# A change to a kernel

A Trainium2 kernel in raw Bass. Each change is traced through the code before it is run; then its result is given, and at the end why.

## The inputs

From the reference program:

~~~python
D_MODEL = 1024
BATCH = 1
SEQ = 256
DEPTH = 2
DEC_BATCH = 8
DEC_SEQ = 8
PAST_LEN = 256
PAGE_SIZE = 128
N_RET_LAYERS = DEPTH // 2
N_MOBA_LAYERS = DEPTH - N_RET_LAYERS
RET_HEADS = 4
RET_DK = D_MODEL // RET_HEADS
RET_DV = 2 * RET_DK
RET_VW = RET_HEADS * RET_DV
RET_CHUNK = 128
ROPE_BASE = 10000.0
MOBA_HEADS = 8
MOBA_HD = D_MODEL // MOBA_HEADS
MOBA_W = MOBA_HEADS * MOBA_HD
MOBA_BLOCK = 256
MOBA_TOPK = 3
MOBA_Q_BLOCK = 64
REL_BUCKETS = 32
REL_MAX_DIST = 128
EPS = 1e-6
kernel_name = "yoco_retention_moba_step"
_drawn_inputs = setup_inputs
def setup_inputs(seed: int = 0) -> dict:
    key = jax.random.key(seed)
    ks = jax.random.split(key, 20)
    n_pages = PAST_LEN // PAGE_SIZE
    n_used = DEC_BATCH * n_pages
    n_phys = n_used + n_used // 4
    def nrm(k, shape, scale):
        return jax.random.normal(k, shape, jnp.float32) * scale
    def gain(k, shape):
        return 1.0 + 0.02 * jax.random.normal(k, shape, jnp.float32)
    ret_in_w = 2 * RET_HEADS * RET_DK + 2 * RET_VW
    return {
        "x_prompt": nrm(ks[0], (BATCH, SEQ, D_MODEL), 1.0),
        "x_sample": nrm(ks[1], (DEC_BATCH, DEC_SEQ, D_MODEL), 1.0),
        "state_ret": nrm(ks[2], (N_RET_LAYERS, DEC_BATCH, RET_HEADS, RET_DK, RET_DV), RET_DK ** -0.5),
        "cache_k": nrm(ks[3], (n_phys, PAGE_SIZE, MOBA_HEADS, MOBA_HD), 1.0),
        "cache_v": nrm(ks[4], (n_phys, PAGE_SIZE, MOBA_HEADS, MOBA_HD), 1.0),
        "page_table": jax.random.permutation(ks[5], n_phys)[:n_used].reshape(DEC_BATCH, n_pages).astype(jnp.int32),
        "ret_norm_w": gain(ks[6], (N_RET_LAYERS, D_MODEL)),
        "ret_w_in": nrm(ks[7], (N_RET_LAYERS, D_MODEL, ret_in_w), D_MODEL ** -0.5),
        "ret_gn_w": gain(ks[8], (N_RET_LAYERS, RET_HEADS, RET_DV)),
        "ret_w_out": nrm(ks[9], (N_RET_LAYERS, RET_VW, D_MODEL), RET_VW ** -0.5),
        "kv_norm_w": gain(ks[10], (D_MODEL,)),
        "w_kv": nrm(ks[11], (D_MODEL, 2 * MOBA_W), D_MODEL ** -0.5),
        "k_norm_w": gain(ks[12], (MOBA_HD,)),
        "moba_norm_w": gain(ks[13], (N_MOBA_LAYERS, D_MODEL)),
        "moba_w_in": nrm(ks[14], (N_MOBA_LAYERS, D_MODEL, 2 * MOBA_W), D_MODEL ** -0.5),
        "q_norm_w": gain(ks[15], (N_MOBA_LAYERS, MOBA_HD)),
        "moba_w_out": nrm(ks[16], (N_MOBA_LAYERS, MOBA_W, D_MODEL), MOBA_W ** -0.5),
        "rel_bias": nrm(ks[17], (REL_BUCKETS, MOBA_HEADS), 0.5),
    }
def setup_inputs(seed=0):
    import zlib
    import numpy as np
    out = dict(_drawn_inputs(seed))
    spreads = {}
    factors = {'ret_gn_w': 5.472,
     'kv_norm_w': 2.907,
     'k_norm_w': 3.073,
     'moba_norm_w': 8.0,
     'q_norm_w': 8.0}
    for name, (base, spread) in spreads.items():
        noise = np.random.default_rng([zlib.crc32(name.encode()), seed]).standard_normal(out[name].shape)
        drawn = base * np.exp(spread * noise) if base else spread * noise
        out[name] = __import__('jax').numpy.asarray(drawn.astype(out[name].dtype))
    for name, factor in factors.items():
        out[name] = (out[name] * factor).astype(out[name].dtype)
    return out
~~~

## The kernel

This version passes the check below. Parts that the changes do not touch are left out, as marked.

~~~python
import math
from contextlib import ExitStack
import numpy as np
import concourse.bass as bass
from concourse import mybir
F32 = mybir.dt.float32
F32R = mybir.dt.float32r
I32 = mybir.dt.int32
ALU = mybir.AluOpType
ACT = mybir.ActivationFunctionType
AX = mybir.AxisListType
P = 128
D = 1024
KT = D // P
TP, TS = 256, 64
T = TP + TS
NSEQ, NEW = 8, 8
RH, DK, DV = 4, 256, 512
MH, HD = 8, 128
PAST, PAGE = 256, 128
NPG = PAST // PAGE
EPS = 1e-6
MASKED = -1e30
BUCKETS, MAX_DIST = 32, 128
CW = 2048
RAW = 3
NST = 8
NCP = 4
FAR = PAST + NEW - 1
LINE = 392
TOK = [(0, P), (P, P), (TP, TS)]
FIRST_K = (2, 3, 0, 1, 4, 5, 6, 7)
PAIRED = ("rv", "mk", "mv", "mo")
TILES = {"rq": 2, "rk": 2, "rv": 3, "rg": 2, "ro": 2, "mq": 2, "mk": 3, "mv": 3, "mg": 2, "mo": 3}
LOG_DECAY = [math.log1p(-(2.0 ** (-5 - h))) for h in range(RH)]
C_COS, C_SIN = 0, T
C_DS = 2 * T
C_QD = C_DS + RH * TS
C_KDP = C_QD + RH * TS
C_KDS = C_KDP + 2 * RH
C_SB = C_KDS + RH
C_DT = C_SB
C_N = C_DT + RH * TP
def shape_constants():
    half = DK // 2
    inv = np.float32(10000.0) ** (-np.arange(half, dtype=np.float32) / half)
    pos = np.concatenate([np.arange(TP), PAST + np.tile(np.arange(NEW), NSEQ)]).astype(np.float32)
# ... lines 48 to 74 left out
    return c.astype(np.float32), eye.astype(np.float32), hot.astype(np.float32)
PS_BANKS = (3, 4, 5, 6)
def key_page(n):
    q, s, pg = n // 4, n % 4 // 2, n % 2
    return NPG * (4 * (q // 2) + 2 * s + q % 2) + pg
def sb_bank(pair):
    return (6, 3, 5, 5)[pair]
def xr_bank(n):
    return (3, 3, 3, 4, 3, 4)[n]
def tile_order(kind, a, b):
    return (2, 0, 1) if (kind, a, b) == ("mo", 1, 1) else tuple(range(TILES[kind]))
def make_schedule():
    chunks, steps, use, used = [], [], {}, [0] * 8
    def fill(bank, *key):
        use[(*key, bank)] = used[bank]
        used[bank] += 1
    tiles, tile_bank = [0], {}
    def chunk(kind, a, b, gaps):
        c = len(chunks)
        chunks.append((kind, a, b))
        steps.append(("CHUNK", c))
        paired, n = kind in PAIRED, TILES[kind]
        starts = {0: 0} if n == 3 else {0: 0, 1: 2}
        mids = {0: 1, 1: 2, 2: 3} if n == 3 else {0: 1, 1: 3}
        size = KT // 2 if paired else KT
        whole = c + 1 if paired and b == 0 else c
        for i in tile_order(kind, a, b):
            if i in starts:
                steps.append(("WS", c + 1, starts[i]))
            if whole == c and paired:
                at = tile_bank[c, i]
            else:
                at = tile_bank[whole, i] = tiles[0] % 3
                tiles[0] += 1
                fill(at, "TILE", whole, i)
            mid, end = gaps[i] if i < len(gaps) and isinstance(gaps[i], tuple) else ([], gaps[i] if i < len(gaps) else [])
            cut = size // 2 if mid else 0
            if mid:
                steps.append(("MM", c, i, at, 0, cut))
            if i in mids:
                steps.append(("WS", c + 1, mids[i]))
            for s in mid:
                add(*s)
            steps.append(("MM", c, i, at, cut, size))
            if whole == c:
                steps.append(("TILE", c, i, at))
            for s in end:
                add(*s)
        steps.append(("ENDCHUNK", c))
    banks = {"RP": (3,), "KT": (3, 4), "SC": (5,), "OP": (6, 7), "SF": (3, 4), "FX": (5,), "XC": (), "UP": (6, 7, 3, 4), "NA": (), "SS": (5,), "SR": (), "SG": (), "SM": (),
             "GNA": (), "US": (), "SH": (), "BT": (6,), "NORM": (7,), "QS": (), "QSS": (7,), "QR": (), "KP": (), "KS": (),
             "KX": (6, 7), "SN": (4,), "MB": (), "SE": (), "SA": (), "SD": (), "SB": (), "PV": (), "YC": (), "YT": (5,), "PG": (), "YA": (), "YB": (),
             "A": (3,), "B": (4,), "C": (6,), "W": (), "SQ": (), "NS": (), "RMS": (), "MP": (), "ME": (), "NB": (),
             "ST": (), "PN": (), "QT": (7,), "XR": ()}
    def add(*s):
        for b in banks[s[0]]:
            fill(b, *s)
        if s[0] == "XC" and s[2] == 0:
            fill(5, "UR", s[1])
        if s[0] == "KS" and s[1] % 2 == 0:
            for b in PS_BANKS:
                fill(b, "PS", s[1] // 2)
        if s[0] == "SB":
            fill(sb_bank(s[1]), *s)
        if s[0] == "XR":
            fill(xr_bank(s[1]), *s)
        if s == ("PV", 0):
            fill(7, "OSM")
        if s == ("NS",):
            fill(5, "NORM", 1)
        if s == ("QS", 0):
            fill(5, "QSS")
        steps.append(s)
    def states(h):
        return [[], [("XC", h, 0), ("XC", h, 1), ("UP", h, 0)], [("UP", h, 1)], [("UP", h, 2)], [("UP", h, 3)], [],
                [("FX", h), ("GNA", h), ("SG", h)], [("US", h)], [], ([("SS", h)], [("SR", h), ("SM", h)])]
# ... lines 151 to 162 left out
    def halves(g):
        return [(g[2 * n], g[2 * n + 1]) for n in range(len(g) // 2)]
    g = [[] for _ in range(32)]
    for at, step in ((0, ("XC", 3, 0)), (0, ("XC", 3, 1)), (1, ("SH", 2)), (4, ("FX", 3)), (4, ("GNA", 3)), (5, ("SG", 3)),
                     (6, ("SS", 3)), (8, ("SR", 3)), (9, ("SM", 3)), (11, ("SH", 3)), (13, ("UP", 3, 0)), (16, ("UP", 3, 1)),
                     (19, ("UP", 3, 2)), (22, ("UP", 3, 3)), (24, ("US", 3))):
# ... lines 169 to 179 left out
    mid = [[], [("RMS",), ("MP", 0), ("ME", 0)]] + [[("ME", n)] + ([("QS", 0)] if n == 5 else []) for n in range(1, MH - 1)]
# ... lines 181 to 183 left out
    end[6].append(("ST", 1))
    for n in range(1, MH):
        end[n].append(("MP", n))
    g = [(mid[n], end[n]) for n in range(MH)]
    for c in range(4):
        chunk("mq", c, 0, g[2 * c:2 * c + 2])
    g = [[] for _ in range(30)]
    g[0].append(("ME", 7))
    g[3] += [("QS", 1), ("QR",)]
    g[5].append(("QT",))
    for n, at in enumerate((0, 1, 2, 3, 6, 7, 8, 9, 12, 13, 14, 15, 18, 19, 20, 21)):
        g[at].append(("KP", n))
    for q, at in enumerate((5, 11, 17, 23)):
        g[at].append(("KS", q))
    g[12].append(("SE", 0))
    g[24].append(("SE", 1))
    g[14].append(("KX", 0))
    g[16].append(("KX", 1))
    g[26].append(("KX", 2))
    g[27].append(("KX", 3))
# ... lines 204 to 210 left out
    for n, at in enumerate((6, 6, 9, 9, 12, 12, 15, 15, 21, 21, 24, 24, 27, 27, 30, 30)):
# ... lines 212 to 219 left out
        for lag, kind in ((4, "A"), (7, "B"), (9, "C")):
# ... lines 221 to 224 left out
    for n, at in enumerate((27, 28, 30, 30, 31, 31)):
# ... lines 226 to 236 left out
def build(nc, a):
# ... lines 238 to 240 left out
    with ctx:
        def sb(name, shape, dt=F32, stack=ctx):
            return stack.enter_context(nc.sbuf_tensor(name, shape, dt))
        def sem(name):
            return ctx.enter_context(nc.semaphore(name))
# ... lines 246 to 269 left out
        W_RET, W_KV, W_MOBA, W_GN, W_Q = 0, 8, 16, 24, 40
        ret = ExitStack()
        def rb(name, shape, dt=F32):
            return sb(name, shape, dt, ret)
# ... lines 274 to 324 left out
        def mb(name, shape, dt=F32):
            return sb(name, shape, dt, moba)
        cache = mb("cache", [P, NCP, D])
        mkT = mb("mkT", [P, MH, T])
# ... lines 329 to 332 left out
        ktc = mb("ktc", [P, 2, MH, P])
# ... lines 334 to 338 left out
        wide = mb("wide", [P, 16, P])
# ... lines 340 to 344 left out
        flat_scr = scr.ap().rearrange("p k t -> p (k t)")
        ktc2 = flat_scr[:, DV:DV + 2 * D].rearrange("p (g x k) -> p g x k", g=2, k=P)
        late_ps = flat_scr[:, 6 * T:8 * T].rearrange("p (s t) -> p s t", s=2)
        own_q = mvp[:, :, D // 2:D].rearrange("p u (x) -> p u x")
        flat_sqs = mvp[:, 0, 0:4 * P]
        sqs = flat_sqs.rearrange("p (g u h s x m) -> p g u h s x m", g=2, u=2, h=2, s=2, x=2)
        q_rows = mvp[:, 1, 0:TP + P]
# ... lines 352 to 362 left out
        bank = [ctx.enter_context(nc.psum_tensor(f"bank{i}", [P, 512], F32)) for i in range(8)]
        v_rows = nc.dram_tensor("v_rows", (NSEQ, 4, NEW, DV), F32, kind="Internal").ap()
        k_rows = nc.dram_tensor("k_rows", (NSEQ, 4, NEW, DK), F32, kind="Internal").ap()
        one_line = nc.dram_tensor("bias_line", (MH, LINE), F32, kind="Internal").ap()
        scratch = nc.dram_tensor("bias_lines", (P, MH, LINE), F32, kind="Internal").ap()
# ... lines 368 to 403 left out
        wide_filled, wide_reset, kt_done, own_q_done = sem("wide_filled"), sem("wide_reset"), sem("kt_done"), sem("own_q_done")
        own_q_cleared = sem("own_q_cleared")
        q_sq_done = sem("q_sq_done")
        cache_loaded = [sem(f"cache_loaded{i}") for i in range(NCP)]
        ks_done = sem("ks_done")
        pv_done = sem("pv_done")
        key_sq_done, key_sum_done, kss_done = sem("key_sq_done"), sem("key_sum_done"), sem("kss_done")
# ... lines 411 to 418 left out
        class Steps:
            def __init__(self, eng, s):
                self.eng, self.s, self.n = eng, s, 0
            def __call__(self, ins):
                ins.then_inc(self.s, 1)
                self.n += 1
            def wait(self):
                self.eng.wait_ge(self.s, self.n)
        def await_free(pe, b, *key):
            if use[(*key, b)]:
                pe.wait_ge(bank_read[b], use[(*key, b)])
        def await_full(eng, b, *key):
            eng.wait_ge(bank_full[b], use[(*key, b)] + 1)
        def await_read(eng, b, *key):
            eng.wait_ge(bank_read[b], use[(*key, b)] + 1)
        def await_lo(eng, c, n):
            if c == 0 and n == 3:
                eng.wait_ge(first_lo_done, 1)
            else:
                eng.wait_ge(w_lo_done, 4 * c + n if c else (2, 1, 3)[n])
        def await_ks(eng, q):
            if q % 2:
                await_full(eng, PS_BANKS[-1], "PS", q // 2)
            else:
                eng.wait_ge(ks_done, q // 2 + 1)
        def window(n, bb):
            return wide[:, n, 24 * bb:24 * bb + 32]
        def keys_turned(n):
            at = ktc if n % 4 < 2 else ktc2
            return at[:, n % 2, :, :]
        def scores_at(p):
            return ps[:, p, :] if p < 2 else late_ps[:, p - 2, :]
        def page_loaded(n):
            return 64 * (n // NCP + 1) if n < 16 else 64 * (16 // NCP) + 16 * ((n - 16) // NCP + 1)
        def x_pieces(c):
            return KT // 2 if chunks[c][0] in PAIRED else KT
        hi_parts = [s for s in steps if s[0] in ("YA", "PG")]
        lo_parts = [s for s in steps if s[0] in ("YB", "PG")]
        def y_hi(*step):
            return 3 * KT + hi_parts.index(step) + 1
        def y_lo(*step):
            return 3 * KT + lo_parts.index(step) + 1
        def await_ret_over(eng):
            for s in range(RH * NSEQ - NST, RH * NSEQ):
                eng.wait_ge(st_stored[s % NST], 16 * (s // NST + 1))
            eng.wait_ge(fin_stored, 16 * RH)
            eng.wait_ge(y_lo_done, RH)
        def qz_at(d):
            flat = qz[:, 256 * d:256 * d + 272].rearrange("p (g x) -> p g x", x=136)
            return flat[:, :, 0:P].rearrange("p g (j m) -> p g j m", m=32)[:, :, :, 0:NEW]
        def y_now(h):
            return raw_qk.ap().rearrange("p a e t -> p (a e) t") if h == 2 else scr[:, 0:4, :]
        def y_parts(h):
            k0 = 4 * (h % 2)
            hi, lo = (ym_hi, ym_lo) if h < 2 else (xn_hi, xn_lo)
            return hi[:, k0:k0 + 4, 0:T], lo[:, k0:k0 + 4, :]
        def residual(n):
            return cache[0:TOK[n // 2][1], n // 2, 512 * (n % 2):512 * (n % 2) + 512]
        def up_bank(b, d):
            return (6, 7, 3, 4)[2 * (b % 2) + d]
        def tile_use(kind, i):
            c = [k for k, x in enumerate(chunks) if x[0] == kind and (kind not in PAIRED or x[2])][i // TILES[kind]]
            return next((s[3], *s[:3]) for s in steps if s[:3] == ("TILE", c, i % TILES[kind]))
        def await_chunk_used(eng, c):
            if chunks[c][0] in PAIRED and chunks[c][2] == 0:
                eng.wait_ge(pair_half, sum(x[0] in PAIRED and x[2] == 0 for x in chunks[0:c + 1]))
            else:
                await_full(eng, *next((s[3], *s[:3]) for s in steps if s[:3] == ("TILE", c, TILES[chunks[c][0]] - 1)))
        def chunk_source(c):
            kind, h, i = chunks[c]
            if kind in PAIRED:
                src, off = {"rv": (a["ret_w_in"][0], 2 * RH * DK), "mk": (a["w_kv"], 0), "mv": (a["w_kv"], D),
                            "mo": (a["moba_w_out"][0], 0)}[kind]
                return src.rearrange("(k p) n -> p k n", p=P)[:, KT // 2 * i:KT // 2 * i + KT // 2, off + 512 * h:off + 512 * h + 512]
            if kind[0] == "r" and kind != "ro":
                col = {"rq": h * DK, "rk": RH * DK + h * DK,
                       "rg": 2 * RH * DK + RH * DV + h * DV + i * 256}[kind]
                return a["ret_w_in"][0].rearrange("(k p) n -> p k n", p=P)[:, :, col:col + 256]
            if kind == "ro":
                return a["ret_w_out"][0].rearrange("(k p) n -> p k n", p=P)[:, KT * h:KT * h + KT, 256 * i:256 * i + 256]
            src, off = {"mq": (a["moba_w_in"][0], 0), "mg": (a["moba_w_in"][0], D)}[kind]
            return src.rearrange("(k p) n -> p k n", p=P)[:, :, off + 256 * h:off + 256 * h + 256]
        def chunk_view(buf, c, s):
            return buf[:, s, :].rearrange("p (k n) -> p k n", k=x_pieces(c))
# ... lines 503 to 505 left out
        def out_rows(name):
            p, s = a[f"{name}_prompt"], a[f"{name}_sample"]
            if name != "y":
                p, s = p.rearrange("b t h d -> b t (h d)"), s.rearrange("b t h d -> b t (h d)")
            return [p[0, 0:P], p[0, P:TP], s.rearrange("b t d -> (b t) d")]
# ... lines 511 to 513 left out
        def _(sp):
            n_stored = [0]
            skew = MH * LINE - 1
            def store(dst, src):
                sp.dma_start(dst, src).then_inc(stored, 16)
                n_stored[0] += 16
            def load_chunk(c):
                if c >= nchunks:
                    return
                if c >= RAW:
                    await_lo(sp, c - RAW, 2)
                    await_lo(sp, c - RAW, 3)
                to, src = chunk_view(w_raw, c, c % RAW), chunk_source(c)
                sp.dma_start(to, src).then_inc(w_loaded[c % RAW], 16)
            def load_state(s):
                if s >= RH * NSEQ:
                    return
                if s >= NST:
                    sp.wait_ge(st_stored[s % NST], 16 * (s // NST))
                elif s < 3:
                    await_full(sp, KT - 1, "X", KT - 1)
                    sp.wait_ge(roots_done, 2)
                sp.dma_start(st[:, s % NST, :].rearrange("p (k e) -> p k e", k=2),
                             st_dram[s % NSEQ, s // NSEQ]).then_inc(st_loaded[s % NST], 16)
            def store_state(s):
                for d in range(2):
                    await_read(sp, up_bank(s, d), "UP", s // NSEQ, s % NSEQ // 2)
                sp.dma_start(st_out[s % NSEQ, s // NSEQ],
                             st[:, s % NST, :].rearrange("p (k e) -> p k e", k=2)).then_inc(st_stored[s % NST], 16)
            def load_pair(pair):
                load_state(2 * pair)
                load_state(2 * pair + 1)
            def store_pair(pair):
                store_state(2 * pair)
                store_state(2 * pair + 1)
            def load_page(n):
                m, vals = (n - 16, True) if n >= 16 else (key_page(n), False)
                if n >= 16 + NCP:
                    sp.wait_ge(pv_done, n - 15 - NCP)
                elif n >= NCP:
                    sp.wait_ge(kt_done, n - NCP + 1)
                page = sp.value_load(pages[0:1, m:m + 1], min_val=0, max_val=a["cache_k"].shape[0] - 1)
                if vals:
                    sp.dma_start(cache[:, n % NCP, :], a["cache_v"][bass.ds(page, 1)].rearrange("o p h d -> p (o h d)"))\
                        .then_inc(cache_loaded[n % NCP], 16)
                    return
                src = a["cache_k"][bass.ds(page, 1)].rearrange("o (c i) h d -> i (o c) (h d)", i=32)
                for g in range(4):
                    sp.dma_start(cache[32 * g:32 * g + 32, n % NCP, :].rearrange("p (c x) -> p c x", c=4), src[:, :, 256 * g:256 * g + 256])\
                        .then_inc(cache_loaded[n % NCP], 16)
            to, src = chunk_view(w_raw, 0, 0), chunk_source(0)
            sp.dma_start(st[:, 0, :], x_rows[0]).then_inc(x_loaded[0], 16)
            sp.dma_start(ident, a["c_eye"][:, 0:P]).then_inc(eye_loaded, 16)
            sp.dma_start(st[:, 1, 0:D // 2], x_rows[1][:, 0:D // 2]).then_inc(x_loaded[1], 16)
            sp.dma_start(st[0:TS, 2, 0:D // 2], x_rows[2][:, 0:D // 2]).then_inc(x_loaded[2], 16)
            sp.dma_start(to[:, 2:4], src[:, 2:4]).then_inc(first_w_loaded, 16)
            sp.dma_start(st[:, 1, D // 2:D], x_rows[1][:, D // 2:D]).then_inc(x_rest[0], 16)
            sp.dma_start(st[0:TS, 2, D // 2:D], x_rows[2][:, D // 2:D]).then_inc(x_rest[1], 16)
            sp.dma_start(to[:, 0:2], src[:, 0:2]).then_inc(second_w_loaded, 16)
            sp.dma_start(to[:, 4:8], src[:, 4:8]).then_inc(w_loaded[0], 16)
            sp.wait_ge(first_w_loaded, 16)
            sp.dma_start(ones[:, :], a["c_eye"][:, P:2 * P]).then_inc(ones_loaded, 16)
# ... lines 576 to 580 left out
            for step in steps:
# ... lines 582 to 646 left out
                elif kind == "US":
                    store_pair(4 * step[1] + 3)
                    load_pair(4 * step[1] + 6)
                elif kind == "ME" and 1 <= step[1] <= NCP:
                    if step[1] == 1:
                        sp.wait_ge(pages_loaded, 16)
                        await_ret_over(sp)
                        sp.dma_start(knw[:, :], bass.AP(a["k_norm_w"].tensor, 0, [[0, P], [1, HD]])).then_inc(knw_loaded, 16)
                    load_page(step[1] - 1)
                elif kind == "ME" and step[1] == 5:
                    sp.wait_ge(lines_stored, 64)
                    for h in range(MH):
                        for s in range(2):
                            r0 = 64 * (h % 2) + 32 * s + 16 * (h // 2 % 2)
                            sp.dma_start(bs[r0:r0 + 16, h // 4, :],
                                         bass.AP(scratch.tensor, h * LINE + FAR - PAST, [[0, 2], [skew, NEW], [1, PAST + NEW]]))\
                                .then_inc(bias_loaded, 16)
                elif kind == "KP":
                    n = step[1]
                    if n:
                        load_page(n + 3)
                    if n == 10:
                        await_full(sp, 5, "QSS")
                        sp.dma_start(tb[:, :, :], bass.AP(scratch.tensor, FAR - P, [[skew, P], [LINE, MH], [1, TP]]))\
# ... lines 671 to 685 left out
                elif kind == "TILE" and chunks[step[1]][0] == "mo":
                    p, t = chunks[step[1]][1], step[2]
                    await_read(sp, *tile_use("mo", 3 * p + t))
                    sp.dma_start(y_out[t][:, 512 * p:512 * p + 512], rows[0:TOK[t][1], t, :]).then_inc(rows_stored, 16)
            for s in range(RH * NSEQ - NST, RH * NSEQ):
                sp.wait_ge(st_stored[s % NST], 16 * (s // NST + 1))
# ... lines 692 to 695 left out
        def _(pe):
            def close(mm, b):
                mm.then_inc(bank_full[b], 1)
            def turn_x(t, c0, m, blocks):
                for kt in blocks:
                    if t == 0 and kt == 3:
                        pe.wait_ge(wcols_done, 1)
                    mm = pe.transpose(bank[kt][:, c0:c0 + m], st[0:m, t, P * kt:P * kt + P], ident[0:m, 0:m])
                    if t == 2:
                        close(mm, kt)
# ... lines 706 to 774 left out
            for step in steps:
# ... lines 776 to 896 left out
                elif kind == "BT":
                    pe.wait_ge(table_loaded, 32)
                    await_free(pe, 6, *step)
                    close(pe.matmul(bank[6][0:MH, 0:FAR + 1], relb[:, :], hot[:, :], start=True, stop=True), 6)
                elif kind == "QS":
                    g = step[1]
                    pe.wait_ge(q_sq_done, 4 * g + 4)
                    if g == 0:
                        pe.wait_ge(wide_cleared, 1)
                        await_free(pe, 5, "QSS")
                    for j in range(4):
                        mm = pe.matmul(bank[5][32 * j:32 * j + 32, 0:TP], pick[:, 1 - g:33 - g], tb[:, 4 * g + j, :],
# ... lines 909 to 914 left out
                elif kind == "QT":
                    await_read(pe, 5, "QSS")
                    await_free(pe, 7, *step)
                    for t in range(3):
                        mm = pe.transpose(bank[7][:, P * t:P * t + P], q_rows[:, P * t:P * t + P], ident)
                    close(mm, 7)
                elif kind == "KS":
                    q = step[1]
                    pe.wait_ge(kt_done, 4 * q + 4)
                    pe.wait_ge(wide_filled, MH)
                    if q % 2 == 0:
                        for b in PS_BANKS:
                            await_free(pe, b, "PS", q // 2)
                    last = {}
                    for e in range(4):
                        for s in range(2):
                            at = 32 * (2 * s + q % 2) - NEW * (q % 2)
                            for h in range(2):
                                for g in range(4):
                                    rows_at, c0 = slice(32 * g, 32 * g + 32), 32 * (2 * h + s)
                                    keys_of = (ktc, ktc2)[s][rows_at, :, 4 * h + e, :]
                                    last[g] = pe.matmul(bank[PS_BANKS[g]][c0:c0 + 32, 0:PAST], wide[rows_at, 8 * h + 2 * e + q // 2, at:at + 32],
                                                        keys_of, start=q % 2 == 0 and e == 0, stop=q % 2 == 1 and e == 3,
                                                        skip_group_check=True)
                    if q % 2:
                        for g in range(4):
                            close(last[g], PS_BANKS[g])
                    else:
                        last[3].then_inc(ks_done, 1)
                elif kind == "KX":
                    c = step[1]
                    for t in range(3):
                        await_read(pe, *tile_use("mk", 3 * (c // 2) + t))
                    def key_columns(i, t):
                        c0 = TOK[t][0]
                        at = 256 * (c % 2) + P * i
                        return pe.transpose(bank[6 + i][:, c0:c0 + P], rows[:, t, at:at + P], ident)
                    if c == 0:
                        pe.wait_ge(pads_cleared, 1)
                    for i in range(2):
                        await_free(pe, 6 + i, *step)
                        key_columns(i, 0)
                        key_columns(i, 1)
                    for i in range(2):
                        close(key_columns(i, 2), 6 + i)
                elif kind == "SN":
                    await_free(pe, 4, *step)
                    await_read(pe, 6, "KX", 3)
                    await_read(pe, 7, "KX", 3)
                    pe.wait_ge(own_q_done, 2)
                    for u in range(4):
# ... lines 966 to 972 left out
                elif kind == "SB":
                    pair = step[1]
                    pe.wait_ge(sa_done, pair + 1)
                    b = sb_bank(pair)
                    await_free(pe, b, *step)
                    for pg in range(2):
                        pe.transpose(bank[b][:, P * pg:P * pg + P], scores_at(pair)[:, P * pg:P * pg + P], ident)
                    close(pe.transpose(bank[b][0:TS, PAST:PAST + P], scores_at(pair)[:, PAST:T], ident), b)
                elif kind == "PV":
                    m = step[1]
                    b, pg = m // 2, m % 2
                    if m == 0:
                        await_free(pe, 7, "OSM")
                    if m % 8 == 0:
                        await_read(pe, sb_bank(2 * (m // 8) + 1), "SB", 2 * (m // 8) + 1)
                    pe.wait_ge(cache_loaded[(16 + m) % NCP], page_loaded(16 + m))
                    for half_at in range(2):
                        u = 2 * (b // 4) + half_at
                        for j in range(4):
                            h = 4 * half_at + j
                            mm = pe.matmul(bank[7][32 * j:32 * j + 32, P * u:P * u + P], window(8 * half_at + 4 * (j // 2) + 2 * pg + j % 2, b % 4),
                                           cache[:, (16 + m) % NCP, P * h:P * h + P], start=m == 0 and half_at == 0, stop=False,
                                           skip_group_check=True)
                    mm.then_inc(pv_done, 1)
                elif kind == "PN":
                    pe.wait_ge(pads_cleared, 1)
# ... lines 999 to 1006 left out
                elif kind == "YT":
                    await_free(pe, 5, *step)
                    await_read(pe, 7, "OSM")
                    for u in range(4):
                        mm = pe.transpose(bank[5][:, P * u:P * u + P], ops[:, P * u:P * u + P], ident)
                    close(mm, 5)
                elif kind == "XR":
                    n = step[1]
                    b, (c0, m) = xr_bank(n), TOK[n // 2]
                    await_free(pe, b, *step)
                    for j in range(4):
                        mm = pe.transpose(bank[b][0:m, P * j:P * j + P], xT[:, 4 * (n % 2) + j, c0:c0 + m], ident)
# ... lines 1019 to 1042 left out
        def _(act):
            done = Steps(act, act_steps)
            def lower_half(dst, b):
                act.activation(dst, bank[b][TS:P, :], ACT.Copy).then_inc(half_done, 1)
            def split_hi(c, n):
                if c >= nchunks:
                    return
                if c == 0 and n < 2:
                    act.wait_ge((second_w_loaded, first_w_loaded)[n], 16)
                elif n == (2 if c == 0 else 0):
                    act.wait_ge(w_loaded[c % RAW], 16 * (c // RAW + 1))
                    if c >= 2:
                        await_chunk_used(act, c - 2)
                part = slice(CW // 4 * n, CW // 4 * (n + 1))
                act.activation(w_hi[:, c % 2, part], w_raw[:, c % RAW, part], ACT.Copy).then_inc(w_hi_done, 1)
# ... lines 1058 to 1065 left out
            for step in steps:
# ... lines 1067 to 1132 left out
                    def scaled(kt):
                        if kt < 2:
                            await_read(act, kt, "X", kt)
                        else:
                            await_full(act, kt, "X", kt)
                        src = xT[:, kt, :] if kt < 2 else bank[kt][:, 0:T]
                        act.activation(xn_hi[:, kt, 0:T], src, ACT.Copy,
                                       scale=wcols[:, W_RET + kt:W_RET + kt + 1]).then_inc(x_hi_done, 1)
                    def keep(kt):
                        act.wait_ge(x_lo_done, kt + 1)
                        act.activation(xT[:, kt, :], bank[kt][:, 0:T], ACT.Copy).then_inc(bank_read[kt], 1)
# ... lines 1144 to 1308 left out
                                         ACT.Sqrt, bias=eps[:, 1:2])
                    ins.then_inc(bank_read[7], 1)
                elif kind == "KX":
                    await_full(act, 7, *step)
                    act.activation(mkT[:, 2 * step[1] + 1, :], bank[7][:, 0:T], ACT.Copy).then_inc(bank_read[7], 1)
                elif kind == "SA":
                    p = step[1]
# ... lines 1316 to 1318 left out
                elif kind == "SB":
# ... lines 1320 to 1325 left out
                    if p == 2:
                        act.wait_ge(pv_done, 8)
                    act.activation(wide[:, 8 * (p % 2):8 * (p % 2) + 8, :].rearrange("p (x y) (s m k) -> p x (y s) m k", x=2, s=2, m=2)[:, :, :, :, 0:NEW],
                                   bank[b][:, 0:PAST].rearrange("p (y s x m t) -> p x (y s) m t", y=4, s=2, x=2, t=NEW), ACT.Copy)
                    act.activation(ptn[0:TS, p, :].rearrange("p (x y m) -> p x y m", x=2, y=4),
                                   bank[b][0:TS, PAST:PAST + P].rearrange("p (y x m) -> p x y m", x=2, y=4), ACT.Copy).then_inc(bank_read[b], 1)
                elif kind == "XR":
                    n = step[1]
                    t, m = n // 2, TOK[n // 2][1]
                    await_full(act, xr_bank(n), *step)
                    act.wait_ge(pv_done, 13 + t)
                    act.activation(residual(n), bank[xr_bank(n)][0:m, :], ACT.Copy).then_inc(bank_read[xr_bank(n)], 1)
                elif kind == "YC":
# ... lines 1339 to 1369 left out
        def _(dve):
            done = Steps(dve, dve_steps)
            def split_lo(c, n):
                if c >= nchunks:
                    return
                part = slice(CW // 4 * n, CW // 4 * (n + 1))
                dve.wait_ge(w_hi_done, 4 * c + n + 1 if c else (2, 1, 3, 4)[n])
                dve.tensor_tensor(w_lo[:, c % 2, part], w_raw[:, c % RAW, part], w_hi[:, c % 2, part].bitcast(F32),
                                  ALU.subtract).then_inc(w_lo_done, 1)
            def normed(kt, col, src):
                dve.scalar_tensor_tensor(scr[:, kt, :], src, wcols[:, col + kt:col + kt + 1], rsb[:, :],
                                         ALU.mult, ALU.mult).then_inc(unsplit_done, 1)
            def parted(sums):
                done(dve.tensor_copy(sums_hi, sums))
                done.wait()
                dve.tensor_tensor(sums_lo, sums, sums_hi.bitcast(F32), ALU.subtract).then_inc(sum_lo_done, 1)
            def lower(kt):
                dve.wait_ge(x_hi_done, kt + 1)
                dve.tensor_tensor(xn_lo[:, kt, :], scr[:, kt, :], xn_hi[:, kt, 0:T].bitcast(F32), ALU.subtract)\
                    .then_inc(x_lo_done, 1)
            n_half = [0]
            def upper_half(dst, b):
                n_half[0] += 1
                dve.wait_ge(half_done, n_half[0])
                return dve.tensor_tensor(dst, bank[b][0:TS, :], dst, ALU.add)
            def values_lo(h, t):
                dve.wait_ge(vp_hi_done, h + 1)
                dve.tensor_tensor(vp_lo[:, t, :], vp[:, t, :], vp_hi[:, t, :].bitcast(F32), ALU.subtract).then_inc(vp_lo_done, 1)
            def own_values_lo(h):
                dve.wait_ge(vs_hi_done, h + 1)
                dve.scalar_tensor_tensor(vs_lo, vs[:, :], rms[0:TS, 2:3], vs_hi.bitcast(F32), ALU.mult, ALU.subtract)\
                    .then_inc(vs_lo_done, 1)
            nk = 0
            for step in steps:
# ... lines 1404 to 1407 left out
                    def scaled_lo(kt):
                        dve.wait_ge(x_hi_done, FIRST_K.index(kt) + 1)
                        src = xT[:, kt, :] if kt < 2 else bank[kt][:, 0:T]
                        dve.scalar_tensor_tensor(xn_lo[:, kt, :], src, wcols[:, W_RET + kt:W_RET + kt + 1],
                                                 xn_hi[:, kt, 0:T].bitcast(F32), ALU.mult, ALU.subtract).then_inc(x_lo_done, 1)
# ... lines 1413 to 1646 left out
                    done.wait()
                elif kind == "KP":
                    n = step[1]
                    dve.wait_ge(cache_loaded[n % NCP], page_loaded(n))
                    if n >= 4:
                        await_ks(dve, n // 4 - 1)
                    dve.transpose(keys_turned(n), cache[:, n % NCP, :].rearrange("p (c x j) -> p x c j", c=4, j=32)).then_inc(kt_done, 1)
                elif kind == "KX":
                    await_full(dve, 6, *step)
                    dve.tensor_copy(mkT[:, 2 * step[1], :], bank[6][:, 0:T]).then_inc(bank_read[6], 1)
                elif kind == "SE":
                    half = step[1]
                    dve.wait_ge(bias_loaded, 32 * MH)
                    for b in PS_BANKS:
                        await_full(dve, b, "PS", half)
                    for x in range(2):
                        for u in range(2):
# ... lines 1664 to 1667 left out
                        if x == 0:
                            await_read(dve, PS_BANKS[0], "PS", half)
                            await_read(dve, PS_BANKS[2], "PS", half)
                elif kind == "SA":
                    p = step[1]
# ... lines 1673 to 1741 left out
        def _(pool):
# ... lines 1743 to 1753 left out
            def spread_queries(h):
                g, x = h // 2, h // 2 % 2
                pool.wait_ge(q_done, h + 1)
                for e in range(4):
                    done.wait()
                    ins = pool.tensor_copy(slots[32 * g:32 * g + 32, 8 * (h % 2) + 2 * e:8 * (h % 2) + 2 * e + 2, :, 16 * x:16 * x + NEW],
                                           mqT[32 * e:32 * e + 32, h, TP:T].rearrange("p (n b t) -> p n b t", n=2, t=NEW))
                    if e < 3:
                        done(ins)
                ins.then_inc(wide_filled, 1)
                pool.wait_ge(wide_filled, h + 1)
# ... lines 1765 to 1767 left out
            for step in steps:
# ... lines 1769 to 1810 left out
                elif kind == "MB":
# ... lines 1812 to 1814 left out
                    pool.memset(pick[:, 1:2], 1.0)
                    pool.memset(wide[:, :, :], 0.0).then_inc(wide_cleared, 1)
                    pool.wait_ge(wide_cleared, 1)
                    pool.memset(mvs[TS:P, :], 0.0)
# ... lines 1819 to 1821 left out
                    done(pool.memset(bn[:, :, :], MASKED))
                elif kind == "ME" and step[1] < MH - 1:
                    spread_queries(step[1])
                elif kind == "KS" and step[1] == 3:
                    await_ks(pool, 3)
                    pool.wait_ge(bn_done, 1)
                    for n, g in enumerate((1, 3)):
                        if n:
# ... lines 1830 to 1849 left out
_OUTS = [("y_prompt", (1, TP, D)), ("y_sample", (NSEQ, NEW, D)),
# ... lines 1851 to 1853 left out
def kernel(**inputs):
# ... lines 1855 to 1860 left out
    for name, v in given.items():
        arrays[f"in_{name}"] = v
        aps[name] = nc.dram_tensor(f"in_{name}", v.shape, mybir.dt.from_np(v.dtype), kind="ExternalInput").ap()
    for name, shape in _OUTS:
        aps[name] = nc.dram_tensor(f"out_{name}", shape, F32, kind="ExternalOutput").ap()
# ... lines 1866 to 1869 left out
~~~

## The check

Each version is built for the chip and then run in the instruction-level simulator with its race detector on. The run must end, and the outputs must be finite and agree with the reference within bounds. A version can fail by a data race, a semaphore race, a deadlock, NaN or inf, wrong values, a read of memory that it has not written, or a refusal by the build. The simulator fills memory that was never written with NaN and refuses most reads of bytes that still belong to an earlier tile.

## Change 1, to the kernel above

~~~diff
--- before.py
+++ after.py
@@ -25,7 +25,7 @@
 CW = 2048
 RAW = 3
 NST = 8
-NCP = 4
+NCP, NSLOT = 4, 6
 FAR = PAST + NEW - 1
 LINE = 392
 TOK = [(0, P), (P, P), (TP, TS)]
@@ -75,8 +75,12 @@
     return c.astype(np.float32), eye.astype(np.float32), hot.astype(np.float32)
 PS_BANKS = (3, 4, 5, 6)
 def key_page(n):
-    q, s, pg = n // 4, n % 4 // 2, n % 2
+    q, pg, s = n // 4, n // 2 % 2, n % 2
     return NPG * (4 * (q // 2) + 2 * s + q % 2) + pg
+def page_slot(n):
+    return n if n < NSLOT else (n - 2) % NCP
+def page_count(n):
+    return sum(64 if m < 16 else 16 for m in range(n + 1) if page_slot(m) == page_slot(n))
 def sb_bank(pair):
     return (6, 3, 5, 5)[pair]
 def xr_bank(n):
@@ -125,15 +129,15 @@
              "GNA": (), "US": (), "SH": (), "BT": (6,), "NORM": (7,), "QS": (), "QSS": (7,), "QR": (), "KP": (), "KS": (),
              "KX": (6, 7), "SN": (4,), "MB": (), "SE": (), "SA": (), "SD": (), "SB": (), "PV": (), "YC": (), "YT": (5,), "PG": (), "YA": (), "YB": (),
              "A": (3,), "B": (4,), "C": (6,), "W": (), "SQ": (), "NS": (), "RMS": (), "MP": (), "ME": (), "NB": (),
-             "ST": (), "PN": (), "QT": (7,), "XR": ()}
+             "ST": (), "PN": (), "QT": (7,), "XR": (), "KN": ()}
     def add(*s):
         for b in banks[s[0]]:
             fill(b, *s)
         if s[0] == "XC" and s[2] == 0:
             fill(5, "UR", s[1])
-        if s[0] == "KS" and s[1] % 2 == 0:
+        if s[0] == "KS" and s[1] % 4 == 0:
             for b in PS_BANKS:
-                fill(b, "PS", s[1] // 2)
+                fill(b, "PS", s[1] // 4)
         if s[0] == "SB":
             fill(sb_bank(s[1]), *s)
         if s[0] == "XR":
@@ -184,6 +188,8 @@
     end[6].append(("ST", 1))
     for n in range(1, MH):
         end[n].append(("MP", n))
+    mid[6].append(("KP", 0))
+    mid[7].append(("KP", 1))
     g = [(mid[n], end[n]) for n in range(MH)]
     for c in range(4):
         chunk("mq", c, 0, g[2 * c:2 * c + 2])
@@ -191,13 +197,15 @@
     g[0].append(("ME", 7))
     g[3] += [("QS", 1), ("QR",)]
     g[5].append(("QT",))
-    for n, at in enumerate((0, 1, 2, 3, 6, 7, 8, 9, 12, 13, 14, 15, 18, 19, 20, 21)):
-        g[at].append(("KP", n))
-    for q, at in enumerate((5, 11, 17, 23)):
-        g[at].append(("KS", q))
-    g[12].append(("SE", 0))
-    g[24].append(("SE", 1))
-    g[14].append(("KX", 0))
+    g[0].append(("KP", 2))
+    g[1].append(("KP", 3))
+    for u, at in enumerate((4, 7, 10, 13, 17, 19, 22, 25)):
+        g[at].append(("KS", u))
+        if u < 6:
+            g[at + 1] += [("KP", 2 * u + 4), ("KP", 2 * u + 5)]
+    g[14].append(("SE", 0))
+    g[26].append(("SE", 1))
+    g[15].append(("KX", 0))
     g[16].append(("KX", 1))
     g[26].append(("KX", 2))
     g[27].append(("KX", 3))
@@ -345,6 +353,7 @@
         flat_scr = scr.ap().rearrange("p k t -> p (k t)")
         ktc2 = flat_scr[:, DV:DV + 2 * D].rearrange("p (g x k) -> p g x k", g=2, k=P)
         late_ps = flat_scr[:, 6 * T:8 * T].rearrange("p (s t) -> p s t", s=2)
+        early_pages = mkT.ap().rearrange("p h t -> p (h t)")[:, 0:2 * D].rearrange("p (n x) -> p n x", n=2)
         own_q = mvp[:, :, D // 2:D].rearrange("p u (x) -> p u x")
         flat_sqs = mvp[:, 0, 0:4 * P]
         sqs = flat_sqs.rearrange("p (g u h s x m) -> p g u h s x m", g=2, u=2, h=2, s=2, x=2)
@@ -404,7 +413,7 @@
         wide_filled, wide_reset, kt_done, own_q_done = sem("wide_filled"), sem("wide_reset"), sem("kt_done"), sem("own_q_done")
         own_q_cleared = sem("own_q_cleared")
         q_sq_done = sem("q_sq_done")
-        cache_loaded = [sem(f"cache_loaded{i}") for i in range(NCP)]
+        cache_loaded = [sem(f"cache_loaded{i}") for i in range(NSLOT)]
         ks_done = sem("ks_done")
         pv_done = sem("pv_done")
         key_sq_done, key_sum_done, kss_done = sem("key_sq_done"), sem("key_sum_done"), sem("kss_done")
@@ -436,20 +445,22 @@
                 eng.wait_ge(first_lo_done, 1)
             else:
                 eng.wait_ge(w_lo_done, 4 * c + n if c else (2, 1, 3)[n])
-        def await_ks(eng, q):
-            if q % 2:
-                await_full(eng, PS_BANKS[-1], "PS", q // 2)
+        def await_ks(eng, u):
+            if u % 4 == 3:
+                await_full(eng, PS_BANKS[-1], "PS", u // 4)
             else:
-                eng.wait_ge(ks_done, q // 2 + 1)
+                eng.wait_ge(ks_done, u + 1 - (u + 1) // 4)
         def window(n, bb):
             return wide[:, n, 24 * bb:24 * bb + 32]
         def keys_turned(n):
-            at = ktc if n % 4 < 2 else ktc2
-            return at[:, n % 2, :, :]
+            return (ktc, ktc2)[n % 2][:, n // 2 % 2, :, :]
+        def page_at(n):
+            at = page_slot(n)
+            return cache[:, at, :] if at < NCP else early_pages[:, at - NCP, :]
         def scores_at(p):
             return ps[:, p, :] if p < 2 else late_ps[:, p - 2, :]
-        def page_loaded(n):
-            return 64 * (n // NCP + 1) if n < 16 else 64 * (16 // NCP) + 16 * ((n - 16) // NCP + 1)
+        def await_page(eng, n):
+            eng.wait_ge(cache_loaded[page_slot(n)], page_count(n))
         def x_pieces(c):
             return KT // 2 if chunks[c][0] in PAIRED else KT
         hi_parts = [s for s in steps if s[0] in ("YA", "PG")]
@@ -473,7 +484,7 @@
             hi, lo = (ym_hi, ym_lo) if h < 2 else (xn_hi, xn_lo)
             return hi[:, k0:k0 + 4, 0:T], lo[:, k0:k0 + 4, :]
         def residual(n):
-            return cache[0:TOK[n // 2][1], n // 2, 512 * (n % 2):512 * (n % 2) + 512]
+            return cache[0:TOK[n // 2][1], (2, 3, 0)[n // 2], 512 * (n % 2):512 * (n % 2) + 512]
         def up_bank(b, d):
             return (6, 7, 3, 4)[2 * (b % 2) + d]
         def tile_use(kind, i):
@@ -548,19 +559,20 @@
                 store_state(2 * pair + 1)
             def load_page(n):
                 m, vals = (n - 16, True) if n >= 16 else (key_page(n), False)
-                if n >= 16 + NCP:
-                    sp.wait_ge(pv_done, n - 15 - NCP)
-                elif n >= NCP:
-                    sp.wait_ge(kt_done, n - NCP + 1)
+                before = n - (NCP if n >= NCP + NSLOT else NSLOT)
+                if before >= 16:
+                    sp.wait_ge(pv_done, before - 15)
+                elif before >= 0:
+                    sp.wait_ge(kt_done, before + 1)
                 page = sp.value_load(pages[0:1, m:m + 1], min_val=0, max_val=a["cache_k"].shape[0] - 1)
                 if vals:
-                    sp.dma_start(cache[:, n % NCP, :], a["cache_v"][bass.ds(page, 1)].rearrange("o p h d -> p (o h d)"))\
-                        .then_inc(cache_loaded[n % NCP], 16)
+                    sp.dma_start(page_at(n), a["cache_v"][bass.ds(page, 1)].rearrange("o p h d -> p (o h d)"))\
+                        .then_inc(cache_loaded[page_slot(n)], 16)
                     return
                 src = a["cache_k"][bass.ds(page, 1)].rearrange("o (c i) h d -> i (o c) (h d)", i=32)
                 for g in range(4):
-                    sp.dma_start(cache[32 * g:32 * g + 32, n % NCP, :].rearrange("p (c x) -> p c x", c=4), src[:, :, 256 * g:256 * g + 256])\
-                        .then_inc(cache_loaded[n % NCP], 16)
+                    sp.dma_start(page_at(n)[32 * g:32 * g + 32, :].rearrange("p (c x) -> p c x", c=4), src[:, :, 256 * g:256 * g + 256])\
+                        .then_inc(cache_loaded[page_slot(n)], 16)
             to, src = chunk_view(w_raw, 0, 0), chunk_source(0)
             sp.dma_start(st[:, 0, :], x_rows[0]).then_inc(x_loaded[0], 16)
             sp.dma_start(ident, a["c_eye"][:, 0:P]).then_inc(eye_loaded, 16)
@@ -647,13 +659,14 @@
                 elif kind == "US":
                     store_pair(4 * step[1] + 3)
                     load_pair(4 * step[1] + 6)
-                elif kind == "ME" and 1 <= step[1] <= NCP:
+                elif kind == "ME" and 1 <= step[1] <= NSLOT and step[1] != 5:
                     if step[1] == 1:
                         sp.wait_ge(pages_loaded, 16)
                         await_ret_over(sp)
                         sp.dma_start(knw[:, :], bass.AP(a["k_norm_w"].tensor, 0, [[0, P], [1, HD]])).then_inc(knw_loaded, 16)
                     load_page(step[1] - 1)
                 elif kind == "ME" and step[1] == 5:
+                    load_page(4)
                     sp.wait_ge(lines_stored, 64)
                     for h in range(MH):
                         for s in range(2):
@@ -663,8 +676,8 @@
                                 .then_inc(bias_loaded, 16)
                 elif kind == "KP":
                     n = step[1]
-                    if n:
-                        load_page(n + 3)
+                    if 1 <= n <= 13:
+                        load_page(n + NSLOT - 1)
                     if n == 10:
                         await_full(sp, 5, "QSS")
                         sp.dma_start(tb[:, :, :], bass.AP(scratch.tensor, FAR - P, [[skew, P], [LINE, MH], [1, TP]]))\
@@ -919,12 +932,13 @@
                         mm = pe.transpose(bank[7][:, P * t:P * t + P], q_rows[:, P * t:P * t + P], ident)
                     close(mm, 7)
                 elif kind == "KS":
-                    q = step[1]
-                    pe.wait_ge(kt_done, 4 * q + 4)
+                    u = step[1]
+                    q, pg = u // 2, u % 2
+                    pe.wait_ge(kt_done, 2 * u + 2)
                     pe.wait_ge(wide_filled, MH)
-                    if q % 2 == 0:
+                    if u % 4 == 0:
                         for b in PS_BANKS:
-                            await_free(pe, b, "PS", q // 2)
+                            await_free(pe, b, "PS", u // 4)
                     last = {}
                     for e in range(4):
                         for s in range(2):
@@ -932,11 +946,12 @@
                             for h in range(2):
                                 for g in range(4):
                                     rows_at, c0 = slice(32 * g, 32 * g + 32), 32 * (2 * h + s)
-                                    keys_of = (ktc, ktc2)[s][rows_at, :, 4 * h + e, :]
-                                    last[g] = pe.matmul(bank[PS_BANKS[g]][c0:c0 + 32, 0:PAST], wide[rows_at, 8 * h + 2 * e + q // 2, at:at + 32],
-                                                        keys_of, start=q % 2 == 0 and e == 0, stop=q % 2 == 1 and e == 3,
+                                    keys_of = (ktc, ktc2)[s][rows_at, pg, 4 * h + e, :]
+                                    last[g] = pe.matmul(bank[PS_BANKS[g]][c0:c0 + 32, P * pg:P * pg + P],
+                                                        wide[rows_at, 8 * h + 2 * e + q // 2, at:at + 32], keys_of,
+                                                        start=u % 4 == 0 and e == 0, stop=u % 4 == 3 and e == 3,
                                                         skip_group_check=True)
-                    if q % 2:
+                    if u % 4 == 3:
                         for g in range(4):
                             close(last[g], PS_BANKS[g])
                     else:
@@ -985,13 +1000,13 @@
                         await_free(pe, 7, "OSM")
                     if m % 8 == 0:
                         await_read(pe, sb_bank(2 * (m // 8) + 1), "SB", 2 * (m // 8) + 1)
-                    pe.wait_ge(cache_loaded[(16 + m) % NCP], page_loaded(16 + m))
+                    await_page(pe, 16 + m)
                     for half_at in range(2):
                         u = 2 * (b // 4) + half_at
                         for j in range(4):
                             h = 4 * half_at + j
                             mm = pe.matmul(bank[7][32 * j:32 * j + 32, P * u:P * u + P], window(8 * half_at + 4 * (j // 2) + 2 * pg + j % 2, b % 4),
-                                           cache[:, (16 + m) % NCP, P * h:P * h + P], start=m == 0 and half_at == 0, stop=False,
+                                           page_at(16 + m)[:, P * h:P * h + P], start=m == 0 and half_at == 0, stop=False,
                                            skip_group_check=True)
                     mm.then_inc(pv_done, 1)
                 elif kind == "PN":
@@ -1309,6 +1324,7 @@
                                          ACT.Sqrt, bias=eps[:, 1:2])
                     ins.then_inc(bank_read[7], 1)
                 elif kind == "KX":
+                    act.wait_ge(kt_done, NSLOT)
                     await_full(act, 7, *step)
                     act.activation(mkT[:, 2 * step[1] + 1, :], bank[7][:, 0:T], ACT.Copy).then_inc(bank_read[7], 1)
                 elif kind == "SA":
@@ -1647,10 +1663,10 @@
                     done.wait()
                 elif kind == "KP":
                     n = step[1]
-                    dve.wait_ge(cache_loaded[n % NCP], page_loaded(n))
+                    await_page(dve, n)
                     if n >= 4:
-                        await_ks(dve, n // 4 - 1)
-                    dve.transpose(keys_turned(n), cache[:, n % NCP, :].rearrange("p (c x j) -> p x c j", c=4, j=32)).then_inc(kt_done, 1)
+                        await_ks(dve, n // 2 - 2)
+                    dve.transpose(keys_turned(n), page_at(n).rearrange("p (c x j) -> p x c j", c=4, j=32)).then_inc(kt_done, 1)
                 elif kind == "KX":
                     await_full(dve, 6, *step)
                     dve.tensor_copy(mkT[:, 2 * step[1], :], bank[6][:, 0:T]).then_inc(bank_read[6], 1)
@@ -1822,8 +1838,8 @@
                     done(pool.memset(bn[:, :, :], MASKED))
                 elif kind == "ME" and step[1] < MH - 1:
                     spread_queries(step[1])
-                elif kind == "KS" and step[1] == 3:
-                    await_ks(pool, 3)
+                elif kind == "KS" and step[1] == 7:
+                    await_ks(pool, 7)
                     pool.wait_ge(bn_done, 1)
                     for n, g in enumerate((1, 3)):
                         if n:
~~~

### Trace

1. The diff, hunk by hunk.
 - `NCP, NSLOT = 4, 6`: two further page slots, 4 and 5.
 - `key_page` swaps the page and sequence order; `page_slot` and `page_count` are new.
 - `banks` gains `KN`; PS bank fills (3 to 6) move to every fourth KS.
 - Schedule: KP 0 and 1 move into the mq gaps, KS becomes eight steps, and SE and KX 0 move.
 - `early_pages` is a view of `mkT`; `cache_loaded` has 6 semaphores.
 - `await_ks`, `keys_turned`, `page_at` and `await_page` are rewritten or new.
 - `residual` takes cache slots (2, 3, 0).
 - `load_page`, SP's ME and KP steps, PE's KS and PV, ACT's KX, DVE's KP and pool's KS follow the new numbering.

2. Slots. `page_slot` gives 0..5 for pages 0..5, then 6→0, 7→1, 8→2, 9→3, 10→0, 16→2, 18→0, 31→1. Does `before` name the previous holder? For n=6..9 it is n-6, which is 0..3; from 10 it is n-4 (10→6, 16→12, 20→16). Slots 4 and 5 are never reused. Page 6 waits `kt_done` 1, page 18 waits 15, and page 20 waits `pv_done` 1. Each is the reader of the old bytes.

3. Counts. Slot 2 holds pages 2, 8, 12, 16: `page_count(16)` = 64·3+16 = 208. Slot 0 at page 18 holds 0, 6, 10, 14, 18: 272. The Trainium skill's DMA page warns that DMAs in flight sharing a semaphore can satisfy a wait for one of them too early. Here the four DMAs of a page are waited on together, and the next page in that slot is issued only after the reader's increment, so only the full sum meets the wait.

4. Turned keys. KP n writes `(ktc, ktc2)[n % 2][:, n // 2 % 2]`. KS u reads both buffers at `pg = u % 2`, so pages 2u and 2u+1. For u=0, `key_page` gives pages of sequences 0 and 2, page 0; for u=1 the same sequences, page 1. Both match `at` for q=u//2 and column `P * pg`. PE waits `2 * u + 2`: 2 at u=0, 10 at u=4, 16 at u=7.

5. Reuse of the turned slots. KP 4 overwrites page 0's place, read by KS 0; it waits `await_ks(0)`. KP 15 overwrites page 11's place, read by KS 5; `15 // 2 - 2` = 5. `ks_done` rises for u=0,1,2,4,5,6. The formula yields 1,2,3 and 4,5,6; u=3 and 7 use bank 6's full count. The increment sits on `last[3]`, the last matmul issued, and the skill states that matmuls complete in program order.

6. PSUM flags. At u=0, e=0 each quadrant of each bank gets one `start`, which clears the whole bank's bits there and writes columns 0:128. Does u=1 accumulate onto old data in 128:256? It has no start, but its bits are clear, so its first matmul overwrites and e=1..3 add. u=2 and 3 (q=1) add to both halves. At u=4 a new start follows `await_free`. Each bank takes one row group g, so no two row tiles share a bank. The `stop` covers only the second column half; the skill says last_mm has no effect, and `skip_group_check=True` remains.

7. Bank order. KS 0 (gap 4) waits bank 5's QSS read, produced around QR in gap 3; QT in gap 5 follows and uses bank 7. SE 0 (14) follows KS 3 (13); KX 0 (15) waits bank 6 read by SE 0. KS 4 is at 17 and KS 7 at 25; SE 1 is added to gap 26 before KX 2, so DVE frees bank 6 before copying KX 2. Lines 204 to 210 are left out; a bank use hidden there cannot be judged.

8. Does SP hang? At KP n (n≥5) it loads n+5 and waits `kt_done` n+2, so KP n+1 must finish. At KP 11 (gap 14), page 16 waits for KP 12 at gap 18. KP 12 needs page 12, loaded at KP 7, and KS 4 is not its gate: `await_ks(4)` is KS 4 in gap 17.

9. Correction to the wording of step 8: KP 12 does wait KS 4, since 12//2-2=4. KS 4 needs kt_done 10, hence pages 8 and 9, loaded at KP 3 and 4. Neither lies behind SP's stalled position. KP 13 waits for KP 14 (gap 20), gated by KS 5 and page 14, the latter loaded at KP 9. Page loads therefore form no cycle. Weights: three raw buffers run ahead, and from the original spacing of six gaps a chunk appears to span six gaps, so a stall of at most four gaps reaches only the next chunk. SP's CHUNK code is left out.

10. `early_pages` takes columns 0:2048 of `mkT`'s 2560. Who else owns those bytes at ME 5 and 6? `mkT` belongs to the `moba` stack, and SP has passed `await_ret_over` at ME 1: states stored, finals stored, last y split. That wait precedes page 4 and 5 on the same queue. The later writers are KX: ACT now has `act.wait_ge(kt_done, NSLOT)`, 6, so pages 4 and 5 are consumed. DVE's KX follows KP 4 and 5 in its own stream and waits bank 6 full, produced by PE after KS 3's wait of 8. Both writers are covered.

11. KP 0 and 1 are earlier. Page 0's DMA is issued at ME 1 and awaited. `ktc` is first written after that arrival, hence after the retention work. KP 1 writes `ktc2`, columns 512:2560 of `scr`, in the gap of mq tile 7, where KP 2 did so only in the mk gaps before. Is `scr` still in use? Whether any split or scratch use falls after this gap lies in lines left out (181 to 183, 1413 to 1646). No printed line shows one.

12. Tails. SP KP 1..13 loads 6..18, the same end as before. ME 5 loads page 4 before the bias DMAs, and ME 6 loads page 5. XR t waits `pv_done` 13+t, so m=12+t is consumed; pages 28, 29, 30 sit in slots 2, 3, 0, as `residual` now says. Pool waits KS 7 before resetting. `late_ps` overlaps `ktc2`, but SE 1 waits PS 1 full, after KS 7.

13. Operands: the transpose input has the same shape, from SBUF; the matmul's moving width falls to 128 within one bank; `early_pages` steps partitions in dim 0 only. `KN` names no printed step and changes nothing.

14. No fault follows from the printed lines. The riskiest new access is the page DMA into `mkT`, closed by `await_ret_over` before it and by ACT's wait on `kt_done` 6 after it. KP 1's early write to `scr` keeps some doubt. The forecast is that the check passes.

Verdict before the run: it passes the check (chance of passing: 73 in 100).

### Result

The version passed the check.

## Why change 1 passed

A near version failed with a data race:

~~~text
RaceCondition: Single-core race (core 0)
WRITE(cache) without proper synchronization with prior op WRITE(cache) that updates cache_loaded0 to 320, but this WRITE only waited on cache_loaded0 >= 304. The prior op is SDMA packets on HWDGE queue of SP (qSPDynamicHW) engines 0,1,2,3,4,5,6,7,8,9,10,11,12,13,14,15 (#308 on engine 0).
Prior Instruction I-1225 :  SP DMACopy out=[dt.float32@cache_set:[[4096, 128], [1, 1024]], R64[SP_bcreg0_lo:SP_bcreg0_hi]] in=[dt.float32@in_cache_v_set:R[SP_tmp_1223][[1024, 128], [1, 1024]], R64[SP_bcreg0_lo:SP_bcreg0_hi]] queue=qSPDynamicHW mode=Copy oob_is_err=True cce_op=AluOpType.bypass single_packet=False ant_dge_precooked=True  update:S[cache_loaded0]+=16
[cut]
~~~

From that version to this one:

~~~diff
--- before.py
+++ after.py
@@ -485,5 +485,5 @@
             return hi[:, k0:k0 + 4, 0:T], lo[:, k0:k0 + 4, :]
         def residual(n):
-            return cache[0:TOK[n // 2][1], n // 2, 512 * (n % 2):512 * (n % 2) + 512]
+            return cache[0:TOK[n // 2][1], (2, 3, 0)[n // 2], 512 * (n % 2):512 * (n % 2) + 512]
         def up_bank(b, d):
             return (6, 7, 3, 4)[2 * (b % 2) + d]
~~~

The easiest thing to break was `residual`, because it reuses the page cache under its own numbering. `page_slot` now puts value pages 28, 29, 30 and 31 in slots 2, 3, 0 and 1. `XR` with `t = n // 2` waits `act.wait_ge(pv_done, 13 + t)`, which shows that pages 28, 29 or 30 have been consumed. The line `(2, 3, 0)[n // 2]` sends each write to that same slot.

The near version kept `n // 2`, so t=0 wrote slot 0 after 13 `PV` steps. Slot 0's counts are 256 after key pages 0, 6, 10 and 14, then 272, 288, 304 and 320 for pages 18, 22, 26 and 30. The message's 304 is therefore page 26, read by `PV` 10, and 320 is page 30's load. The unnamed later WRITE is likely ACT's `residual(0)`: nothing orders it against that load.

Before the change the slot was `n % NCP`, with pages 28, 29 and 30 in 0, 1 and 2, so `n // 2` was right. The rule comes from the code and the message: a write into a slot needs a wait that covers the slot's last load and its reader.

On a chip. No chip run of this version is shown, and a pass in the simulator leaves that open.

The trace in hindsight. Step 12 decided it: "pages 28, 29, 30 sit in slots 2, 3, 0" is what the near version lacked. Step 14 named the page DMA into `mkT` as the riskiest access instead; that access is ordered.

Step 8 is false: "KS 4 is not its gate". KP 12 calls `await_ks(dve, n // 2 - 2)`, and 12 // 2 - 2 is 4; step 9 corrects this.

Steps 7, 9 and 11 rested partly on left-out lines: bank uses there, SP's CHUNK code with a guessed six gaps per chunk, and other uses of `scr`. The simulator pass settles those doubts for the check, including KP 1's early write to `ktc2`.

To carry over. When a change renumbers the slots of a shared buffer, recompute which slot the last occupants hold, and check that every later reuse under another index waits for that slot's own last load and reader.
